# Attention front end: value projection computed feature-major and transposed on the tensor engine, dedicated q_diag storage zeroed once, and a new order for query staging and early convolution taps

A Trainium2 kernel in raw Bass, reviewed for correctness before it was run.

## The reference

~~~python
import math
import jax, jax.numpy as jnp
from jax import lax
import numpy as np
D_MODEL = 1024
BATCH = 1
SEQ = 2048
DEPTH = 1
CHUNK = 64
PLE_DIM = 256
CONV_DIM = 512
CONV_WIDTH = 31
N_HEADS = 8
N_KV_HEADS = 2
HEAD_DIM = 64
ATTN_DIM = N_HEADS * HEAD_DIM
KV_DIM = N_KV_HEADS * HEAD_DIM
GROUP = N_HEADS // N_KV_HEADS
WINDOW = 128
WINDOW_CHUNKS = WINDOW // CHUNK
ROPE_THETA = 10000.0
D_FF = 2816
FFN_CONV_WIDTH = 3
N_BRANCHES = 2
EPS = 1e-6
IN_DIM = 2 * CONV_DIM + ATTN_DIM + 2 * KV_DIM + N_BRANCHES * D_MODEL
kernel_name = "hybrid_conformer_swa_sink_gated_block"
def rms_norm(x, g):
    xf = x.astype(jnp.float32)
    y = xf * lax.rsqrt(jnp.mean(xf * xf, axis=-1, keepdims=True) + EPS)
    return (y * g.astype(jnp.float32)).astype(x.dtype)
def layer_norm(x, g, b):
    xf = x.astype(jnp.float32)
    mu = jnp.mean(xf, axis=-1, keepdims=True)
    var = jnp.mean(jnp.square(xf - mu), axis=-1, keepdims=True)
    y = (xf - mu) * lax.rsqrt(var + EPS)
    return (y * g.astype(jnp.float32) + b.astype(jnp.float32)).astype(x.dtype)
def causal_depthwise_conv(x, w, b):
    K, C = w.shape
    y = lax.conv_general_dilated(
        x, w[:, None, :].astype(x.dtype), window_strides=(1,), padding=[(K - 1, 0)],
        dimension_numbers=('NWC', 'WIO', 'NWC'), feature_group_count=C)
    return y + b.astype(x.dtype)
def apply_rope(t, positions):
    half = HEAD_DIM // 2
    inv_freq = ROPE_THETA ** (-jnp.arange(half, dtype=jnp.float32) / half)
    ang = positions.astype(jnp.float32)[..., None] * inv_freq
    cos = jnp.cos(ang)[:, :, None, :]
    sin = jnp.sin(ang)[:, :, None, :]
    tf = t.astype(jnp.float32)
    t1, t2 = tf[..., :half], tf[..., half:]
    return jnp.concatenate([t1 * cos - t2 * sin, t2 * cos + t1 * sin], axis=-1).astype(t.dtype)
def sliding_window_sink_attention(q, k, v, sinks):
    B, S = q.shape[0], q.shape[1]
    nc = S // CHUNK
    qc = q.reshape(B, nc, CHUNK, N_KV_HEADS, GROUP, HEAD_DIM)
    kc = k.reshape(B, nc, CHUNK, N_KV_HEADS, HEAD_DIM)
    vc = v.reshape(B, nc, CHUNK, N_KV_HEADS, HEAD_DIM)
    def band(t):
        pad = jnp.zeros_like(t[:, :WINDOW_CHUNKS - 1])
        tp = jnp.concatenate([pad, t], axis=1)
        return jnp.concatenate([tp[:, j:j + nc] for j in range(WINDOW_CHUNKS)], axis=2)
    kb, vb = band(kc), band(vc)
    scale = HEAD_DIM ** -0.5
    scores = jnp.einsum('bnqhgd,bnkhd->bnhgqk', qc, kb,
                        preferred_element_type=jnp.float32) * scale
    key_chunk = (jnp.arange(nc)[:, None] - (WINDOW_CHUNKS - 1)
                 + jnp.arange(WINDOW)[None, :] // CHUNK)
    valid = (key_chunk >= 0)[None, :, None, None, None, :]
    scores = jnp.where(valid, scores, -jnp.inf)
    sink = sinks.astype(jnp.float32).reshape(1, 1, N_KV_HEADS, GROUP, 1, 1)
    m = jnp.maximum(jnp.max(scores, axis=-1, keepdims=True), sink)
    pr = jnp.exp(scores - m)
    denom = jnp.sum(pr, axis=-1, keepdims=True) + jnp.exp(sink - m)
    pr = (pr / denom).astype(v.dtype)
    out = jnp.einsum('bnhgqk,bnkhd->bnqhgd', pr, vb)
    return out.reshape(B, S, ATTN_DIM)
def _normal(k, shape, scale):
    return jax.random.normal(k, shape, jnp.float32) * scale
def setup_inputs(seed: int = 0) -> dict:
    key = jax.random.key(seed)
    ks = jax.random.split(key, 24)
    L, D = DEPTH, D_MODEL
    gain = lambda k, n: 1.0 + _normal(k, (L, n), 0.05)
    return {
        "x": _normal(ks[0], (BATCH, SEQ, D), 1.0),
        "p": _normal(ks[1], (DEPTH, BATCH, SEQ, PLE_DIM), 1.0),
        "positions": (jnp.arange(SEQ, dtype=jnp.int32)[None, :]
                      + jax.random.randint(ks[2], (BATCH, 1), 0, 1024, dtype=jnp.int32)),
        "g_pre_mix": gain(ks[3], D),
        "w_in": _normal(ks[4], (L, D, IN_DIM), D ** -0.5),
        "conv_dw_w": _normal(ks[5], (L, CONV_WIDTH, CONV_DIM), CONV_WIDTH ** -0.5),
        "conv_dw_b": _normal(ks[6], (L, CONV_DIM), 0.02),
        "conv_ln_g": gain(ks[7], CONV_DIM),
        "conv_ln_b": _normal(ks[8], (L, CONV_DIM), 0.02),
        "w_conv_out": _normal(ks[9], (L, CONV_DIM, D), CONV_DIM ** -0.5),
        "attn_sinks": _normal(ks[10], (L, N_HEADS), 1.0),
        "w_attn_out": _normal(ks[11], (L, ATTN_DIM, D), ATTN_DIM ** -0.5),
        "w_out": _normal(ks[12], (L, D, D), D ** -0.5),
        "g_post_mix": gain(ks[13], D),
        "g_pre_ffn": gain(ks[14], D),
        "w_up": _normal(ks[15], (L, D, 2 * D_FF), D ** -0.5),
        "ffn_dw_w": _normal(ks[16], (L, FFN_CONV_WIDTH, D_FF), FFN_CONV_WIDTH ** -0.5),
        "ffn_dw_b": _normal(ks[17], (L, D_FF), 0.02),
        "w_down": _normal(ks[18], (L, D_FF, D), D_FF ** -0.5),
        "g_post_ffn": gain(ks[19], D),
        "w_ple": _normal(ks[20], (L, PLE_DIM, D), PLE_DIM ** -0.5),
        "w_ple_gate": _normal(ks[21], (L, D, D), D ** -0.5),
    }
def reference(x, p, positions, g_pre_mix, w_in, conv_dw_w, conv_dw_b, conv_ln_g, conv_ln_b,
              w_conv_out, attn_sinks, w_attn_out, w_out, g_post_mix, g_pre_ffn, w_up,
              ffn_dw_w, ffn_dw_b, w_down, g_post_ffn, w_ple, w_ple_gate):
    B, S, D = x.shape
    h = x
    split_at = [2 * CONV_DIM, 2 * CONV_DIM + ATTN_DIM, 2 * CONV_DIM + ATTN_DIM + KV_DIM,
                2 * CONV_DIM + ATTN_DIM + 2 * KV_DIM]
    for i in range(DEPTH):
        u = rms_norm(h, g_pre_mix[i])
        z = u @ w_in[i]
        z_glu, q, k, v, z_gate = jnp.split(z, split_at, axis=-1)
        a, b = jnp.split(z_glu, 2, axis=-1)
        c = a * jax.nn.sigmoid(b)
        c = causal_depthwise_conv(c, conv_dw_w[i], conv_dw_b[i])
        c = jax.nn.silu(layer_norm(c, conv_ln_g[i], conv_ln_b[i]))
        y_conv = c @ w_conv_out[i]
        q = apply_rope(q.reshape(B, S, N_HEADS, HEAD_DIM), positions)
        k = apply_rope(k.reshape(B, S, N_KV_HEADS, HEAD_DIM), positions)
        v = v.reshape(B, S, N_KV_HEADS, HEAD_DIM)
        y_attn = sliding_window_sink_attention(q, k, v, attn_sinks[i]) @ w_attn_out[i]
        gates = jax.nn.sigmoid(z_gate).reshape(B, S, N_BRANCHES, D)
        y = gates[:, :, 0, :] * y_conv + gates[:, :, 1, :] * y_attn
        h = h + rms_norm(y @ w_out[i], g_post_mix[i])
        u = rms_norm(h, g_pre_ffn[i])
        gate, val = jnp.split(u @ w_up[i], 2, axis=-1)
        gate = causal_depthwise_conv(gate, ffn_dw_w[i], ffn_dw_b[i])
        f = (jax.nn.gelu(gate, approximate=True) * val) @ w_down[i]
        h = h + rms_norm(f, g_post_ffn[i])
        h = h + (p[i] @ w_ple[i]) * jax.nn.sigmoid(h @ w_ple_gate[i])
    return h
_drawn_inputs = setup_inputs
def setup_inputs(seed=0):
    import zlib
    import numpy as np
    out = dict(_drawn_inputs(seed))
    spreads = {}
    factors = {'conv_ln_b': 3.695, 'attn_sinks': 8.0, 'ffn_dw_b': 5.066}
    for name, (base, spread) in spreads.items():
        noise = np.random.default_rng([zlib.crc32(name.encode()), seed]).standard_normal(out[name].shape)
        drawn = base * np.exp(spread * noise) if base else spread * noise
        out[name] = __import__('jax').numpy.asarray(drawn.astype(out[name].dtype))
    for name, factor in factors.items():
        out[name] = (out[name] * factor).astype(out[name].dtype)
    return out
~~~

## The kernel before

This version passed the check below.

Parts that the change does not touch are left out, as marked.

~~~python
from contextlib import ExitStack
import numpy as np
import concourse.bass as bass
from concourse import mybir
F32 = mybir.dt.float32
F32R = mybir.dt.float32r
I32 = mybir.dt.int32
ALU = mybir.AluOpType
ACT = mybir.ActivationFunctionType
AX = mybir.AxisListType
ds = bass.ds
P = 128
D = 1024
SEQ = 2048
T = 512
CHUNKS = SEQ // T
TT = T // P
KD_ = D // P
CONV = 512
NC = CONV // P
TAPS = 31
HALO = TAPS - 1
EARLY = 15
LATE = TAPS - EARLY
TAPS_A, TAPS_B = 6, 10
HEADS = 8
HD = 64
PAIRS = HEADS // 2
CH = 64
SUB = T // CH
FF = 2816
NF = FF // P
F1 = 16
F2 = NF - F1
PLE = 256
NP = PLE // P
EPS = 1e-6
SCALE = HD ** -0.5
SLOTS = 3
B_GLU = 0
B_QKV = B_GLU + 2 * NC
B_GA = B_QKV + PAIRS + 2
B_MRG = B_GA + KD_
B_WO = B_MRG + 2 * KD_
# ... lines 45 to 48 left out
B_WP = B_DN2 + F2 * KD_ // 8
B_PG = B_WP + NP * KD_ // 8
NB = B_PG + KD_
assert NB == 122 and all(b % 2 == 0 for b in (B_QKV, B_GA, B_MRG, B_WO, B_UP1, B_DN1, B_UP2, B_DN2, B_WP, B_PG, NB))
COLS = {}
# ... lines 54 to 59 left out
NCOL = sum(w for _, w in COLS.values())
N_X, N_LN, N_POST, N_PRE, N_PF = range(5)
NORMS = 5
Q_LN, Q_POST, Q_PRE, Q_PF = 0, NC, NC + KD_, NC + 2 * KD_
NQ = NC + 3 * KD_
TWO_PI = 2 * np.pi
# ... lines 66 to 68 left out
MAGIC = 1.5 * 2 ** 23
PI_IN = 3.1415925
def build_kernel(nc, x, p, positions, weights, columns, identity, split_weights, out):
    with ExitStack() as ctx:
# ... lines 73 to 81 left out
        K = 1024
# ... lines 83 to 106 left out
        ffn_halo = sb("ffn_halo", [P, NF, 2], F32)
        k_dup = sb("k_dup", [P, 2, CH + T], F32)
        v_odd = sb("v_odd", [P, TT, P], F32)
        v_even = sb("v_even", [P, TT + 1, P], F32)
        at = region(22 * K)
        junk = sb("junk", [P, D], F32, at + 8 * K)
        u_tmp = sb("u_tmp", [P, 2, T], F32, at + 4 * K)
        qT = sb("qT", [P, PAIRS, T], F32, at)
        cos_t = sb("cos_t", [P, T], F32, at + 8 * K)
        sin_t = sb("sin_t", [P, T], F32, at + 10 * K)
        angle = sb("angle", [P, T], F32, at + 14 * K)
        turns = sb("turns", [P, T], F32, at + 16 * K)
        trig = sb("trig", [P, 2, T], F32, at + 18 * K)
        glu_sg = sb("glu_sg", [P, 2, T], F32, at + 12 * K)
        rope_a = sb("rope_a", [P, 2, T], F32, at + 12 * K)
        rope_b = sb("rope_b", [P, 2, T], F32, at + 16 * K)
        prob = sb("prob", [P, 2, PAIRS, P], F32, at + 8 * K)
        probT = sb("probT", [P, 2, PAIRS, P], F32, at + 12 * K)
        v_cur = sb("v_cur", [P, 2, 2, 2, HD], F32, at + 16 * K)
        q_diag = sb("q_diag", [P, 2, PAIRS, P], F32, at + 18 * K)
        silu_c = sb("silu_c", [P, 2, T], F32, at + 8 * K)
        gate_b = sb("gate_b", [P, 2, T], F32, at)
        part_a = sb("part_a", [P, 2, T], F32, at + 4 * K)
        part_b = sb("part_b", [P, 2, T], F32, at + 8 * K)
        y_tmp = sb("y_tmp", [P, 2, T], F32, at + 12 * K)
        h_tmp = sb("h_tmp", [P, 2, T], F32, at + 12 * K)
        g_in = sb("g_in", [P, 2, 2 + T], F32, at)
        g_conv = sb("g_conv", [P, 2, T], F32, at + 4 * K + 64)
        g_act = sb("g_act", [P, 2, T], F32, at + 8 * K + 64)
        f_val = sb("f_val", [P, 2, T], F32, at + 12 * K + 64)
        f_tmp = sb("f_tmp", [P, 2, T], F32, at + 16 * K + 64)
        ple_sg = sb("ple_sg", [P, 2, T], F32, at)
        ple_t = sb("ple_t", [P, 2, T], F32, at + 4 * K)
        pos_i = sb("pos_i", [P, T], I32)
        ssum = sb("ssum", [P, T], F32)
        sq = sb("sq", [P, 2, T], F32)
        diag = sb("diag", [P, TT, P], F32)
        r_ffn = sb("r_ffn", [P, T], F32)
        ident = sb("ident", [P, P], F32)
        ones = sb("ones", [P, P], F32)
        col = sb("col", [P, NCOL], F32)
        prev_bias = sb("prev_bias", [P, CH], F32)
        x_ss = sb("x_ss", [P, TT], F32)
        n_root = sb("n_root", [P, TT], F32)
        n_var = sb("n_var", [P, TT], F32)
        n_r = sb("n_r", [P, TT], F32)
# ... lines 153 to 160 left out
        ps = ctx.enter_context(nc.psum_tensor("ps", [P, 8, T], F32))
        SMALL, BC = 6, 7
        XT_BANK = 2
        QK_BANK = 2, 3, 0, 1, 4
        V_BANK = 5
        GA_BANK = 2
        SC = 0
        PV = 6
        GB_BANK, CV_BANK, AT_BANK = (0, 2), (1, 3), (4, 5)
        WO_BANK = 0, 2, 6, 7, 1, 3, 4, 5
        DN1_BANK = 4
        DN2_BANK = 4, 5, 0, 1
        PLE_BANK = 2, 3, 4, 5, 0, 1, 2, 3
        PG_BANK = 4, 5, 0, 1, 2, 3, 4, 5
        OT_BANK = 6, 7, 0, 1
        def column(name, i=0):
            first, n = COLS[name]
            return col[:, ds(first + i, 1)] if not isinstance(i, int) else col[:, first + i:first + i + 1]
        def column_range(name):
            first, n = COLS[name]
# ... lines 181 to 183 left out
        def sem(name):
            return ctx.enter_context(nc.semaphore(name))
        const_loaded, x_loaded, pos_loaded, p_loaded, out_stored = map(
            sem, ("const_loaded", "x_loaded", "pos_loaded", "p_loaded", "out_stored"))
        w_loaded = [sem(f"w_loaded_{i}") for i in range(SLOTS)]
        w_stored = [sem(f"w_stored_{i}") for i in range(SLOTS)]
        setup = sem("setup")
        block_done = sem("block_done")
        w_hi_ready = sem("w_hi_ready")
        w_lo_ready = sem("w_lo_ready")
        x_squared = sem("x_squared")
        xt_done, h_loaded, ut_ready, u_hi_ready, u_ready = map(
            sem, ("xt_done", "h_loaded", "ut_ready", "u_hi_ready", "u_ready"))
        root_ready, norm_step, diag_ready, bc_ready = map(sem, ("root_ready", "norm_step", "diag_ready", "bc_ready"))
        sq_ready, ss_added, ss_zeroed, ssum_done = map(sem, ("sq_ready", "ss_added", "ss_zeroed", "ssum_done"))
        trig_step, trig_ready, trig_done = map(sem, ("trig_step", "trig_ready", "trig_done"))
        glu_sig, glu_done, halo_in, conv_tap = map(sem, ("glu_sig", "glu_done", "halo_in", "conv_tap"))
        rope_swapped, rope_step, rope_done, k_halo, v_step, v_ready = map(
            sem, ("rope_swapped", "rope_step", "rope_done", "k_halo", "v_step", "v_ready"))
        q_diag_ready, q_zeroed, v_cur_ready, qk_done, sm_step, sm_ready, exp_done, pn_ready, t_done, pt_ready, pv_done, \
            ao_hi, ao_lo, gate_a_ready = map(sem, (
                "q_diag_ready", "q_zeroed", "v_cur_ready", "qk_done", "sm_step", "sm_ready", "exp_done", "pn_ready", "t_done",
                "pt_ready", "pv_done", "ao_hi", "ao_lo", "gate_a_ready"))
        ln_summed, mean_ready, ln_centred, ln_scaled, silu_ready, c_hi, c_lo = map(
            sem, ("ln_summed", "mean_ready", "ln_centred", "ln_scaled", "silu_ready", "c_hi", "c_lo"))
        gate_b_ready, part_a_ready, merged, yt_ready, y_hi_ready, y_lo_ready, y2_out = map(
            sem, ("gate_b_ready", "part_a_ready", "merged", "yt_ready", "y_hi_ready", "y_lo_ready", "y2_out"))
        mid_step, h_mid, u2_hi, u2_lo, r_ffn_ready = map(sem, ("mid_step", "h_mid", "u2_hi", "u2_lo", "r_ffn_ready"))
        ffn_step, g_in_ready, tap0_ready, conv3_done, gelu_ready, val_read, ft_ready, f_hi_ready, f_lo_ready = map(
            sem, ("ffn_step", "g_in_ready", "tap0_ready", "conv3_done", "gelu_ready", "val_read", "ft_ready",
                  "f_hi_ready", "f_lo_ready"))
        d1_out, d2_acc, pt_done, p_hi, p_lo, ple_out = map(sem, ("d1_out", "d2_acc", "pt_done", "p_hi", "p_lo", "ple_out"))
        pn_step = sem("pn_step")
        h3_step, h3_mid, h3_hi, h3_lo, ple_sig, ple_mul, out_ready, ot_done, os_out = map(
            sem, ("h3_step", "h3_mid", "h3_hi", "h3_lo", "ple_sig", "ple_mul", "out_ready", "ot_done", "os_out"))
        SETUPS = 7
        block = ctx.enter_context(nc.Block())
        @block.sync
        def _(sp):
            sp.dma_start(col[:, :], columns).then_inc(const_loaded, 16)
            sp.dma_start(ident[:, :], identity).then_inc(const_loaded, 16)
            def load_x(token):
                sp.dma_start(x_rows[:, :, :], x[ds(token, T), :].rearrange("(t p) d -> p t d", p=P)).then_inc(x_loaded, 16)
            def load_positions(token):
                sp.dma_start(pos_i[:, :], positions[0:1, ds(token, T)].broadcast_to([P, T])).then_inc(pos_loaded, 16)
            load_x(0)
            load_positions(0)
            def load_block(b, c):
                n = c * NB + b
                slot = n % SLOTS
                if n >= SLOTS:
                    sp.wait_ge(block_done, n - SLOTS + 1)
                    if n - SLOTS < NB:
                        sp.wait_ge(w_stored[slot], (n // SLOTS) * 32)
                if c == 0:
                    sp.dma_start(w_stage[:, slot].rearrange("p k n -> p (k n)"), weights[b]).then_inc(w_loaded[slot], 16)
                else:
                    sp.dma_start(w_hi[:, slot].bitcast(F32).rearrange("p k n -> p (k n)"), split_weights[b, 0]).then_inc(w_loaded[slot], 16)
                    sp.dma_start(w_lo[:, slot].bitcast(F32).rearrange("p k n -> p (k n)"), split_weights[b, 1]).then_inc(w_loaded[slot], 16)
            def store_block(b):
                slot = b % SLOTS
                sp.wait_ge(w_lo_ready, b + 1)
                sp.dma_start(split_weights[b, 0], w_hi[:, slot].bitcast(F32).rearrange("p k n -> p (k n)")).then_inc(w_stored[slot], 16)
                sp.dma_start(split_weights[b, 1], w_lo[:, slot].bitcast(F32).rearrange("p k n -> p (k n)")).then_inc(w_stored[slot], 16)
            for c in range(CHUNKS):
                for b in range(NB):
                    if b == B_UP1:
                        sp.wait_ge(c_lo, c * NC + NC)
                        sp.dma_start(p_rows[:, :, :], p[ds(c * T, T), :].rearrange("(t p) d -> p t d", p=P)).then_inc(p_loaded, 16)
                        load_positions(((c + 1) & (CHUNKS - 1)) * T)
                    if c == 0 and b >= SLOTS - 1:
# ... lines 255 to 267 left out
        def _(act):
# ... lines 269 to 287 left out
            for c in range(0, CHUNKS):
                def split(half, par):
                    b = 2 * half + par
                    if c * NB + b >= 2:
                        act.wait_ge(block_done, c * NB + b - 1)
                    if c > 0 or b >= NB:
                        return
                    act.wait_ge(w_loaded[b % SLOTS], (b // SLOTS + 1) * 16)
                    copy(w_hi[:, b % SLOTS], w_stage[:, b % SLOTS], ACT.Copy).then_inc(w_hi_ready, 1)
                def split_block(b):
                    split(b // 2, b % 2)
                def done(b):
                    act.wait_ge(block_done, c * NB + b + 1)
                def square(q, src, slot):
                    act.wait_ge(ss_added, c * NQ + q + 1)
# ... lines 303 to 305 left out
                def u_tiles(i):
                    for n in range(2):
                        act.wait_ge(ut_ready, c * KD_ + 2 * i + (n + 1))
                        copy(u_hi[:, 2 * i + n], u_tmp[:, n], ACT.Copy).then_inc(u_hi_ready, 1)
                for i in range(0, 2):
                    u_tiles(i)
# ... lines 312 to 318 left out
                act.wait_ge(trig_ready, c * 2 + 2)
                copy(cos_t[:, :], trig[:, 1], ACT.Sin).then_inc(trig_done, 1)
                act.wait_ge(out_stored, c * (16 * KD_) + 16 * KD_)
                split_block(B_GLU + 5)
                for j in range(NC):
                    if j >= 2:
                        split(B_GLU // 2 + j + 1, 0)
                    done(B_GLU + max(2 * j + 1, 3))
                    act.wait_ge(glu_done, c * NC + j + 1)
                    copy(glu_sg[:, j % 2], ps[:, 2 * j + 1], ACT.Sigmoid).then_inc(glu_sig, 1)
                    if j >= 2:
                        split(B_GLU // 2 + j + 1, 1)
                for j in range(PAIRS + 1):
                    split_block(B_QKV + j + 2)
                    done(B_QKV + j)
                    if j == 0:
                        act.wait_ge(trig_done, c * 2 + 2)
                    if j >= 2:
                        act.wait_ge(rope_done, c * (PAIRS + 1) + j - 1)
                    for q in range(4):
                        last = copy(rope_b[32 * q:32 * q + 32, j % 2], ps[32 * (q ^ 1):32 * (q ^ 1) + 32, QK_BANK[j]],
                                    ACT.Copy)
                    last.then_inc(rope_swapped, 1)
                def attend_q(i):
                    for s in range(2):
                        now = ds(2 * CH * i + CH * s, CH)
                        copy(q_diag[0:CH, s, :, 0:CH], qT[0:CH, :, now], ACT.Copy)
                        copy(q_diag[CH:P, s, :, CH:P], qT[CH:P, :, now], ACT.Copy).then_inc(q_diag_ready, 1)
                act.wait_ge(rope_done, (c + 1) * (PAIRS + 1))
                act.wait_ge(q_zeroed, c + 1)
                attend_q(0)
                split_block(B_GA + 1)
                done(B_QKV + PAIRS + 1)
                v_new = four(ps[:, V_BANK])
                copy(v_even[CH:P, 0], v_even[CH:P, TT], ACT.Copy)
                copy(v_odd[:, :, :], v_new, ACT.Copy).then_inc(v_step, 1)
                act.wait_ge(v_step, c + 1)
                copy(v_even[0:CH, 0:TT], v_new[0:CH], ACT.Copy)
                copy(v_even[CH:P, 1:TT + 1], v_new[CH:P], ACT.Copy).then_inc(v_ready, 1)
                def attend_exp(i):
                    for s in range(2):
                        act.wait_ge(sm_ready, c * SUB + 2 * i + (s + 1))
                        for a in range(PAIRS):
                            copy(prob[:, s, a], ps[:, SC + s, P * a:P * a + P], ACT.Exp, bias=s_neg[:, s, a:a + 1],
                                 scale=SCALE, accum_out=s_den[:, s, a:a + 1])
                        copy(s_sinke[:, s], s_sink[:, s], ACT.Exp).then_inc(exp_done, 1)
                def attend(i, more):
                    for s, v in enumerate((v_even, v_odd)):
                        src = v[:, ds(i, 1)].rearrange("p o (g d) -> p (o g) d", g=2)
                        for twice in range(2):
                            last = copy(v_cur[:, s, :, twice], src, ACT.Copy)
                        last.then_inc(v_cur_ready, 1)
                    if more:
                        attend_q(i + 1)
                    split(B_GA // 2 + i + 1, 0)
                    split(B_GA // 2 + i + 1, 1)
                    for s in range(2):
                        act.wait_ge(t_done, c * SUB + 2 * i + (s + 1))
                        copy(probT[:, s], four(ps[:, PV + s]), ACT.Copy).then_inc(pt_ready, 1)
                    for s in range(2):
                        copy(gate_a[:, 2 * i + s], ps[:, GA_BANK + s], ACT.Sigmoid).then_inc(gate_a_ready, 1)
                    for s in range(2):
# ... lines 381 to 383 left out
                        copy(ca_hi[0:CH, NC:, now], ao[0:CH, :, 0:CH], ACT.Copy)
                        copy(ca_hi[CH:P, NC:, now], ao[CH:P, :, CH:P], ACT.Copy).then_inc(ao_hi, 1)
                    if more:
                        attend_exp(i + 1)
                act.wait_ge(v_ready, c + 1)
                attend_exp(0)
                for i in range(0, SUB // 2 - 1):
# ... lines 391 to 409 left out
                for j in range(NC):
# ... lines 411 to 414 left out
                    act.wait_ge(silu_ready, c * NC + j + 1)
                    copy(ca_hi[:, j], silu_c[:, j % 2], ACT.Copy).then_inc(c_hi, 1)
                    if j == 1:
                        split_block(B_MRG + 5)
                def merge_y(i):
                    for n in range(2):
                        act.wait_ge(yt_ready, c * KD_ + 2 * i + (n + 1))
                        copy(y_hi[:, 2 * i + n], y_tmp[:, n], ACT.Copy).then_inc(y_hi_ready, 1)
                split_block(B_MRG + 6)
                merge_y(0)
# ... lines 425 to 437 left out
                def out_projection(j):
                    done(B_WO + max(j, 3))
                    square(Q_POST + j, ps[:, WO_BANK[j]], j % 2)
                    copy(acc[:, j], ps[:, WO_BANK[j]], ACT.Copy).then_inc(y2_out, 1)
                for b in range(2, 6):
                    split_block(B_WO + b)
# ... lines 444 to 474 left out
                act.wait_ge(bc_ready, c * NORMS + N_PRE + 1)
                copy(r_ffn[:, :], ps[:, BC], ACT.Copy).then_inc(r_ffn_ready, 1)
                split_block(B_UP1 + 5)
                def up(i, n, first_block, first_tile, splits=True):
# ... lines 479 to 488 left out
                    act.wait_ge(ft_ready, item)
                    copy(f_hi[:, 2 * i + (first_tile % F1 + n)], f_tmp[:, n], ACT.Copy).then_inc(f_hi_ready, 1)
                up(0, 0, B_UP1, 0, splits=False)
                split_block(B_UP1 + 6)
# ... lines 493 to 499 left out
                for i in range(0, KD_ // 2):
                    for n in range(2):
                        split(B_DN1 // 2 + 2 * i + (n + 1), 0)
                        split(B_DN1 // 2 + 2 * i + (n + 1), 1)
                        copy(acc[:, 2 * i + n], ps[:, DN1_BANK + n], ACT.Copy).then_inc(d1_out, 1)
                for k in range(NP):
                    act.wait_ge(pt_done, c * NP + k + 1)
                    copy(f_hi[:, F1 - NP + k], ps[:, PV + k], ACT.Copy).then_inc(p_hi, 1)
                for i in range(0, F2 // 2):
                    for n in range(2):
# ... lines 510 to 519 left out
                for j in range(6):
                    if j == 0:
                        split(B_WP // 2 + 1, 0)
                    done(B_WP + j // 4)
                    copy(ple[:, j], ps[:, PLE_BANK[j]], ACT.Copy).then_inc(ple_out, 1)
                def h3_tiles(i):
                    for n in range(2):
                        act.wait_ge(h3_mid, c * KD_ + 2 * i + (n + 1))
                        copy(y_hi[:, 2 * i + n], h[:, 2 * i + n], ACT.Copy).then_inc(h3_hi, 1)
                h3_tiles(0)
                split(B_PG // 2, 1)
# ... lines 531 to 535 left out
                for j in range(6, KD_):
                    copy(ple[:, j], ps[:, PLE_BANK[j]], ACT.Copy).then_inc(ple_out, 1)
                def ple_gate(j):
                    done(B_PG + max(j, 3))
                    act.wait_ge(out_ready, c * KD_ + j + 1)
                    copy(ple_sg[:, j % 2], ps[:, PG_BANK[j]], ACT.Sigmoid).then_inc(ple_sig, 1)
                def out_rows(f):
                    act.wait_ge(ot_done, c * KD_ + f + 1)
                    copy(ple[:, f], ps[:, OT_BANK[f % 4]], ACT.Copy).then_inc(os_out, 1)
                    act.wait_ge(os_out, c * KD_ + f + 5)
                    act.dma_start(out[ds(c * T, T), P * f:P * f + P].rearrange("(t p) d -> p t d", p=P),
# ... lines 547 to 574 left out
        def _(pe):
            pe.wait_ge(const_loaded, 32)
            pe.wait_ge(setup, SETUPS)
            for c in range(0, CHUNKS):
                def ready(b):
                    if c == 0:
                        pe.wait_ge(w_lo_ready, b + 1)
                    else:
                        n = c * NB + b
                        slot = n % SLOTS
                        first = -(-(NB - slot) // SLOTS)
                        pe.wait_ge(w_loaded[slot], 16 * first + 32 * (n // SLOTS + 1 - first))
                def product(bank, b, kk, hi, lo, start, stop):
                    slot = (c * NB + b) % SLOTS
                    nc.tensor.matmul(bank, w_hi[:, slot, kk], hi, start=start, stop=False)
                    nc.tensor.matmul(bank, w_hi[:, slot, kk], lo, start=False, stop=False)
                    return nc.tensor.matmul(bank, w_lo[:, slot, kk], hi, start=False, stop=stop)
                def full_block(b, bank, hi, lo, between=None):
                    ready(b)
                    for k in range(8):
                        if k == 4 and between is not None:
                            between()
                        last = product(ps[:, bank], b, k, hi[:, k], lo[:, k], k == 0, k == 7)
                    last.then_inc(block_done, 1)
                def four_by_tile(b, banks, hi, lo, hi_there, lo_there):
                    for k in range(8):
# ... lines 601 to 611 left out
                        if k % 2 == 1:
                            last.then_inc(block_done, 1)
                def token_sums(n, q_end):
                    pe.wait_ge(ss_added, c * NQ + (q_end + 2))
                    for t in range(TT):
                        last = nc.tensor.matmul(ps[:, SMALL, t:t + 1], ssum[:, P * t:P * t + P], ones[:, 0:1],
                                                start=True, stop=True)
                    last.then_inc(ssum_done, 1)
                def spread(n):
                    pe.wait_ge(diag_ready, c * NORMS + (n + 1))
                    nc.tensor.matmul(ps[:, BC], ones[:, :], diag[:, :, :].rearrange("p t n -> p (t n)"),
                                     start=True, stop=True).then_inc(bc_ready, 1)
                pe.wait_ge(x_loaded, c * 16 + 16)
                pe.wait_ge(ple_sig, c * KD_ + 2)
                for f in range(KD_):
                    if f >= 4:
                        pe.wait_ge(h_loaded, c * KD_ + f - 3)
                    for t in range(TT):
                        last = nc.tensor.transpose(ps[:, XT_BANK + f % 4, P * t:P * t + P], x_rows[:, t, P * f:P * f + P], ident[:, :])
                    last.then_inc(xt_done, 1)
                pe.wait_ge(os_out, c * KD_ + 4)
                spread(N_X)
                pe.wait_ge(h_loaded, c * KD_ + KD_)
                four_by_tile(B_GLU, (0, 1, 2, 3), u_hi, u_lo, u_hi_ready, u_ready)
                for b in range(4, 8):
                    full_block(B_GLU + b, b, u_hi, u_lo)
                for j in range(PAIRS + 1):
                    glu_tile = QK_BANK[j] // 2
                    pe.wait_ge(glu_done, c * NC + (glu_tile + 3))
                    full_block(B_QKV + j, QK_BANK[j], u_hi, u_lo)
                ready(B_QKV + PAIRS + 1)
                v_slot = (c * NB + B_QKV + PAIRS + 1) % SLOTS
                for t in range(TT):
                    tok = slice(P * t, P * t + P)
                    for k in range(8):
                        nc.tensor.matmul(ps[:, V_BANK, tok], u_hi[:, k, tok], w_hi[:, v_slot, k], start=(k == 0), stop=False)
                        nc.tensor.matmul(ps[:, V_BANK, tok], u_lo[:, k, tok], w_hi[:, v_slot, k], start=False, stop=False)
                        last = nc.tensor.matmul(ps[:, V_BANK, tok], u_hi[:, k, tok], w_lo[:, v_slot, k], start=False, stop=(k == 7))
                last.then_inc(block_done, 1)
                pe.wait_ge(rope_done, c * (PAIRS + 1) + 4)
                def scores(i):
                    for s in range(2):
                        pe.wait_ge(q_diag_ready, c * SUB + 2 * i + (s + 1))
                        for a in range(PAIRS):
                            lhs = q_diag[:, s, a]
                            g = a // 2
                            if s == 0:
                                nc.tensor.matmul(ps[:, SC, P * a:P * a + CH], lhs, k_dup[:, g, ds(2 * CH * i + CH, CH)],
                                                 start=True, stop=True)
                                last = nc.tensor.matmul(ps[:, SC, P * a + CH:P * a + P], lhs, k_dup[:, g, ds(2 * CH * i, CH)],
                                                        start=True, stop=True)
                            else:
                                last = nc.tensor.matmul(ps[:, SC + 1, P * a:P * a + P], lhs,
                                                        k_dup[:, g, ds(2 * CH * i + CH, 2 * CH)], start=True, stop=True)
                        last.then_inc(qk_done, 1)
                def attend(i, more):
                    for n in range(2):
                        ready(B_GA + 2 * i + n)
                        pe.wait_ge(gate_a_ready, c * KD_ + 2 * i + (n + 1))
                        for k in range(8):
                            last = product(ps[:, GA_BANK + n], B_GA + 2 * i + n, k, u_hi[:, k], u_lo[:, k], k == 0, k == 7)
                        last.then_inc(block_done, 1)
                    for s in range(2):
                        pe.wait_ge(pn_ready, c * SUB + 2 * i + (s + 1))
                        pe.wait_ge(ao_lo, c * SUB + 2 * i + (s + 1))
                        for a in range(PAIRS):
                            last = nc.tensor.transpose(ps[:, PV + s, P * a:P * a + P], prob[:, s, a], ident[:, :])
                        last.then_inc(t_done, 1)
                    if more:
                        scores(i + 1)
                    for s in range(2):
                        pe.wait_ge(pt_ready, c * SUB + 2 * i + (s + 1))
                        pe.wait_ge(v_cur_ready, c * SUB + 2 * i + (s + 1))
                        for a in range(PAIRS):
                            last = nc.tensor.matmul(ps[:, PV + s, P * a:P * a + P],
                                                    v_cur[:, s, a // 2].rearrange("p t d -> p (t d)"), probT[:, s, a],
                                                    start=True, stop=True)
                        last.then_inc(pv_done, 1)
                scores(0)
                for i in range(0, SUB // 2 - 1):
                    attend(i, True)
                attend(SUB // 2 - 1, False)
                def attention_outs(i, b):
                    ready(b)
                    for n in range(2):
                        pe.wait_ge(merged, c * KD_ + 2 * i + (n + 1))
                        for k in range(NC):
                            last = product(ps[:, AT_BANK[n]], b, NC * n + k, ca_hi[:, NC + k], ca_lo[:, NC + k],
                                           k == 0, k == NC - 1)
                    last.then_inc(block_done, 1)
                def conv_outs(i, b):
                    ready(b)
                    pe.wait_ge(merged, c * KD_ + 2 * i + 2)
                    for k in range(NC):
                        pe.wait_ge(c_lo, c * NC + (k + 1))
                        for n in range(2):
                            last = product(ps[:, CV_BANK[n]], b, 2 * k + n, ca_hi[:, k], ca_lo[:, k], k == 0, k == NC - 1)
                    last.then_inc(block_done, 1)
                def conv_mean():
                    pe.wait_ge(ao_lo, c * SUB + (SUB + 2))
                    pe.wait_ge(ln_summed, c * (NC - 1) + NC - 1)
                    nc.tensor.matmul(ps[:, BC], ones[:, :], ssum[:, :], start=True, stop=True).then_inc(mean_ready, 1)
                full_block(B_MRG, GB_BANK[0], u_hi, u_lo)
                pe.wait_ge(gate_a_ready, c * KD_ + (KD_ + 2))
                full_block(B_MRG + 1, GB_BANK[1], u_hi, u_lo, between=conv_mean)
# ... lines 717 to 752 left out
                for i in range(0, KD_ // 2):
                    for n in range(2):
                        pe.wait_ge(d1_out, c * KD_ + 2 * i + (n + 1))
                        for k in range(F1):
# ... lines 757 to 760 left out
                            if k % 8 == 7:
                                last.then_inc(block_done, 1)
                pe.wait_ge(p_loaded, c * 16 + 16)
                for k in range(NP):
# ... lines 765 to 771 left out
                for j in range(KD_):
# ... lines 773 to 776 left out
                    for k in range(F2):
# ... lines 778 to 783 left out
                        if q % 8 == 7:
                            last.then_inc(block_done, 1)
                def ple_out_tile(j):
                    if j == 0:
# ... lines 788 to 792 left out
                    for k in range(NP):
# ... lines 794 to 797 left out
                        if q % 8 == 7:
                            last.then_inc(block_done, 1)
                for j in range(6):
                    if j == 3:
# ... lines 802 to 830 left out
        def _(dve):
            V = nc.vector
# ... lines 833 to 879 left out
            for c in range(0, CHUNKS):
                def done(b):
                    dve.wait_ge(block_done, c * NB + b + 1)
                def zero_sum(which):
                    V.memset(ssum[:, :], 0.0).then_inc(ss_zeroed, 1)
# ... lines 885 to 908 left out
                def tap(j, t, count, beside):
# ... lines 910 to 914 left out
                    else:
                        dve.wait_ge(conv_tap, c * (NC * TAPS) + (count - beside + 1))
                        V.scalar_tensor_tensor(dst, src, column("conv_w", t + j * TAPS), dst, ALU.mult,
                                               ALU.add).then_inc(conv_tap, 1)
                def early_taps(pair, first, end):
                    for t in range(first, end):
                        for n in range(2):
                            tap(2 * pair + n, t, 2 * (pair * EARLY + t) + n, 2)
                def glu(pair):
                    for j in (2 * pair, 2 * pair + 1):
                        dve.wait_ge(glu_sig, c * NC + j + 1)
                        V.tensor_tensor(conv_in[:, j, HALO:], ps[:, 2 * j], glu_sg[:, j % 2], ALU.mult).then_inc(glu_done, 1)
                    dve.wait_ge(glu_done, c * NC + 2 * pair + 4)
                dve.wait_ge(glu_sig, c * NC + 1)
                V.tensor_copy(conv_in[:, :, 0:HALO], conv_halo[:, :, :]).then_inc(halo_in, 1)
                dve.wait_ge(halo_in, c + 1)
                glu(0)
                early_taps(0, 0, EARLY)
                glu(1)
                V.tensor_copy(conv_halo[:, :, :], conv_in[:, :, T:])
                dve.wait_ge(trig_done, c * 2 + 2)
                V.tensor_copy(k_dup[:, :, 0:CH], k_dup[:, :, T:T + CH]).then_inc(k_halo, 1)
                dve.wait_ge(k_halo, c + 1)
                for j in range(PAIRS + 1):
                    early_taps(1, min(EARLY, 4 * j), min(EARLY, 4 * j + 4))
                    if j == PAIRS:
                        V.memset(q_diag[:, :, :, :], 0.0).then_inc(q_zeroed, 1)
                    at = (c * (PAIRS + 1) + j) * 2
                    done(B_QKV + j)
                    dve.wait_ge(rope_swapped, c * (PAIRS + 1) + j + 1)
                    V.tensor_tensor(rope_a[:, j % 2], ps[:, QK_BANK[j]], cos_t[:, :], ALU.mult).then_inc(rope_step, 1)
                    V.tensor_tensor(rope_b[:, j % 2], rope_b[:, j % 2], sin_t[:, :], ALU.mult).then_inc(rope_step, 1)
                    dve.wait_ge(rope_step, at + 2)
                    if j < PAIRS:
                        V.tensor_tensor(qT[:, j], rope_a[:, j % 2], rope_b[:, j % 2], ALU.add).then_inc(rope_done, 1)
                    else:
                        for g in range(2):
                            for to in range(2):
                                last = V.tensor_tensor(k_dup[CH * to:CH * to + CH, g, CH:], rope_a[CH * g:CH * g + CH, j % 2],
                                                       rope_b[CH * g:CH * g + CH, j % 2], ALU.add)
                        last.then_inc(rope_done, 1)
                    dve.wait_ge(rope_done, c * (PAIRS + 1) + j + 1)
                def score_maxima(i):
                    first = i == 0
                    step = [0 if first else 1]
                    def link(ins):
                        step[0] += 1
                        ins.then_inc(sm_step, 1)
                        dve.wait_ge(sm_step, c * (SUB // 2 * 4 + 1) + i * 4 + step[0])
                    for s in range(2):
                        scores = four(ps[:, SC + s])
                        dve.wait_ge(qk_done, c * SUB + 2 * i + (s + 1))
                        if s == 0 and first:
                            link(V.tensor_tensor(scores[:, :, CH:], scores[:, :, CH:],
                                                 prev_bias[:, :].unsqueeze(1).broadcast_to([P, PAIRS, CH]), ALU.add))
                            V.memset(prev_bias[:, :], 0.0)
                        link(V.tensor_reduce(s_max[:, s], scores, AX.X, ALU.max))
# ... lines 972 to 974 left out
                def attend(i, more):
# ... lines 976 to 1000 left out
                    if more:
                        taps(TAPS_B, LATE)
                        dve.wait_ge(conv_tap, c * (NC * TAPS) + NC * EARLY + i * LATE + LATE)
                score_maxima(0)
                for i in range(0, SUB // 2 - 1):
# ... lines 1006 to 1203 left out
def column_array(g_pre_mix, conv_dw_w, conv_dw_b, conv_ln_g, conv_ln_b, g_post_mix, g_pre_ffn, ffn_dw_w, ffn_dw_b,
# ... lines 1205 to 1212 left out
    parts = {
# ... lines 1214 to 1217 left out
        "inv_freq": np.tile(inv_freq, P // half)[:, None], "sin_sign": sign[:, None],
# ... lines 1219 to 1221 left out
def kernel(x, p, positions, g_pre_mix, w_in, conv_dw_w, conv_dw_b, conv_ln_g, conv_ln_b, w_conv_out, attn_sinks,
# ... lines 1223 to 1238 left out
    args = {k: nc.dram_tensor(f"in_{k}", a.shape, mybir.dt.from_np(a.dtype), kind="ExternalInput").ap()
            for k, a in arrays.items()}
    split_weights = nc.dram_tensor("split_weights", (NB, 2, P, 8 * P), F32, kind="Internal").ap()
    out = nc.dram_tensor("out_h", (SEQ, D), F32, kind="ExternalOutput").ap()
# ... lines 1243 to 1246 left out
~~~

## The change

The value projection becomes an ordinary weight-stationary block with 512-wide moving operands. Its feature-major result is copied to `v_feat` and turned back into token rows by four tensor-engine transposes. `q_diag` gets its own storage, so its off-diagonal zeros are written once rather than per chunk. The first query blocks are staged before the key tile arrives, and the early convolution taps are moved around the rope steps so that scores can start sooner.

~~~diff
--- before.py
+++ after.py
@@ -122,9 +122,8 @@
         rope_b = sb("rope_b", [P, 2, T], F32, at + 16 * K)
         prob = sb("prob", [P, 2, PAIRS, P], F32, at + 8 * K)
         probT = sb("probT", [P, 2, PAIRS, P], F32, at + 12 * K)
         v_cur = sb("v_cur", [P, 2, 2, 2, HD], F32, at + 16 * K)
-        q_diag = sb("q_diag", [P, 2, PAIRS, P], F32, at + 18 * K)
         silu_c = sb("silu_c", [P, 2, T], F32, at + 8 * K)
         gate_b = sb("gate_b", [P, 2, T], F32, at)
         part_a = sb("part_a", [P, 2, T], F32, at + 4 * K)
         part_b = sb("part_b", [P, 2, T], F32, at + 8 * K)
@@ -136,8 +135,10 @@
         f_val = sb("f_val", [P, 2, T], F32, at + 12 * K + 64)
         f_tmp = sb("f_tmp", [P, 2, T], F32, at + 16 * K + 64)
         ple_sg = sb("ple_sg", [P, 2, T], F32, at)
         ple_t = sb("ple_t", [P, 2, T], F32, at + 4 * K)
+        q_diag = sb("q_diag", [P, 2, PAIRS, P], F32)
+        v_feat = sb("v_feat", [P, T], F32)
         pos_i = sb("pos_i", [P, T], I32)
         ssum = sb("ssum", [P, T], F32)
         sq = sb("sq", [P, 2, T], F32)
         diag = sb("diag", [P, TT, P], F32)
@@ -197,10 +198,10 @@
         root_ready, norm_step, diag_ready, bc_ready = map(sem, ("root_ready", "norm_step", "diag_ready", "bc_ready"))
         sq_ready, ss_added, ss_zeroed, ssum_done = map(sem, ("sq_ready", "ss_added", "ss_zeroed", "ssum_done"))
         trig_step, trig_ready, trig_done = map(sem, ("trig_step", "trig_ready", "trig_done"))
         glu_sig, glu_done, halo_in, conv_tap = map(sem, ("glu_sig", "glu_done", "halo_in", "conv_tap"))
-        rope_swapped, rope_step, rope_done, k_halo, v_step, v_ready = map(
-            sem, ("rope_swapped", "rope_step", "rope_done", "k_halo", "v_step", "v_ready"))
+        rope_swapped, rope_step, rope_done, k_halo, v_out, vt_done, v_step, v_ready = map(
+            sem, ("rope_swapped", "rope_step", "rope_done", "k_halo", "v_out", "vt_done", "v_step", "v_ready"))
         q_diag_ready, q_zeroed, v_cur_ready, qk_done, sm_step, sm_ready, exp_done, pn_ready, t_done, pt_ready, pv_done, \
             ao_hi, ao_lo, gate_a_ready = map(sem, (
                 "q_diag_ready", "q_zeroed", "v_cur_ready", "qk_done", "sm_step", "sm_ready", "exp_done", "pn_ready", "t_done",
                 "pt_ready", "pv_done", "ao_hi", "ao_lo", "gate_a_ready"))
@@ -327,29 +328,32 @@
                     act.wait_ge(glu_done, c * NC + j + 1)
                     copy(glu_sg[:, j % 2], ps[:, 2 * j + 1], ACT.Sigmoid).then_inc(glu_sig, 1)
                     if j >= 2:
                         split(B_GLU // 2 + j + 1, 1)
+                def attend_q(i):
+                    for s in range(2):
+                        now = ds(2 * CH * i + CH * s, CH)
+                        copy(q_diag[0:CH, s, :, 0:CH], qT[0:CH, :, now], ACT.Copy)
+                        copy(q_diag[CH:P, s, :, CH:P], qT[CH:P, :, now], ACT.Copy).then_inc(q_diag_ready, 1)
                 for j in range(PAIRS + 1):
                     split_block(B_QKV + j + 2)
+                    if j == PAIRS:
+                        act.wait_ge(rope_done, c * (PAIRS + 1) + PAIRS)
+                        act.wait_ge(q_zeroed, 1)
+                        attend_q(0)
                     done(B_QKV + j)
                     if j == 0:
                         act.wait_ge(trig_done, c * 2 + 2)
-                    if j >= 2:
+                    if 2 <= j < PAIRS:
                         act.wait_ge(rope_done, c * (PAIRS + 1) + j - 1)
                     for q in range(4):
                         last = copy(rope_b[32 * q:32 * q + 32, j % 2], ps[32 * (q ^ 1):32 * (q ^ 1) + 32, QK_BANK[j]],
                                     ACT.Copy)
                     last.then_inc(rope_swapped, 1)
-                def attend_q(i):
-                    for s in range(2):
-                        now = ds(2 * CH * i + CH * s, CH)
-                        copy(q_diag[0:CH, s, :, 0:CH], qT[0:CH, :, now], ACT.Copy)
-                        copy(q_diag[CH:P, s, :, CH:P], qT[CH:P, :, now], ACT.Copy).then_inc(q_diag_ready, 1)
-                act.wait_ge(rope_done, (c + 1) * (PAIRS + 1))
-                act.wait_ge(q_zeroed, c + 1)
-                attend_q(0)
                 split_block(B_GA + 1)
                 done(B_QKV + PAIRS + 1)
+                copy(v_feat[:, :], ps[:, V_BANK], ACT.Copy).then_inc(v_out, 1)
+                act.wait_ge(vt_done, c + 1)
                 v_new = four(ps[:, V_BANK])
                 copy(v_even[CH:P, 0], v_even[CH:P, TT], ACT.Copy)
                 copy(v_odd[:, :, :], v_new, ACT.Copy).then_inc(v_step, 1)
                 act.wait_ge(v_step, c + 1)
@@ -638,21 +642,15 @@
                 for j in range(PAIRS + 1):
                     glu_tile = QK_BANK[j] // 2
                     pe.wait_ge(glu_done, c * NC + (glu_tile + 3))
                     full_block(B_QKV + j, QK_BANK[j], u_hi, u_lo)
-                ready(B_QKV + PAIRS + 1)
-                v_slot = (c * NB + B_QKV + PAIRS + 1) % SLOTS
-                for t in range(TT):
-                    tok = slice(P * t, P * t + P)
-                    for k in range(8):
-                        nc.tensor.matmul(ps[:, V_BANK, tok], u_hi[:, k, tok], w_hi[:, v_slot, k], start=(k == 0), stop=False)
-                        nc.tensor.matmul(ps[:, V_BANK, tok], u_lo[:, k, tok], w_hi[:, v_slot, k], start=False, stop=False)
-                        last = nc.tensor.matmul(ps[:, V_BANK, tok], u_hi[:, k, tok], w_lo[:, v_slot, k], start=False, stop=(k == 7))
-                last.then_inc(block_done, 1)
+                full_block(B_QKV + PAIRS + 1, V_BANK, u_hi, u_lo)
                 pe.wait_ge(rope_done, c * (PAIRS + 1) + 4)
                 def scores(i):
                     for s in range(2):
                         pe.wait_ge(q_diag_ready, c * SUB + 2 * i + (s + 1))
+                        if i == 0 and s == 0:
+                            pe.wait_ge(rope_done, (c + 1) * (PAIRS + 1))
                         for a in range(PAIRS):
                             lhs = q_diag[:, s, a]
                             g = a // 2
                             if s == 0:
@@ -663,8 +661,13 @@
                             else:
                                 last = nc.tensor.matmul(ps[:, SC + 1, P * a:P * a + P], lhs,
                                                         k_dup[:, g, ds(2 * CH * i + CH, 2 * CH)], start=True, stop=True)
                         last.then_inc(qk_done, 1)
+                def value_rows():
+                    pe.wait_ge(v_out, c + 1)
+                    for t in range(TT):
+                        last = nc.tensor.transpose(ps[:, V_BANK, P * t:P * t + P], v_feat[:, P * t:P * t + P], ident[:, :])
+                    last.then_inc(vt_done, 1)
                 def attend(i, more):
                     for n in range(2):
                         ready(B_GA + 2 * i + n)
                         pe.wait_ge(gate_a_ready, c * KD_ + 2 * i + (n + 1))
@@ -687,8 +690,9 @@
                                                     v_cur[:, s, a // 2].rearrange("p t d -> p (t d)"), probT[:, s, a],
                                                     start=True, stop=True)
                         last.then_inc(pv_done, 1)
                 scores(0)
+                value_rows()
                 for i in range(0, SUB // 2 - 1):
                     attend(i, True)
                 attend(SUB // 2 - 1, False)
                 def attention_outs(i, b):
@@ -935,10 +939,9 @@
                 dve.wait_ge(trig_done, c * 2 + 2)
                 V.tensor_copy(k_dup[:, :, 0:CH], k_dup[:, :, T:T + CH]).then_inc(k_halo, 1)
                 dve.wait_ge(k_halo, c + 1)
                 for j in range(PAIRS + 1):
-                    early_taps(1, min(EARLY, 4 * j), min(EARLY, 4 * j + 4))
-                    if j == PAIRS:
+                    if j == PAIRS - 1 and c == 0:
                         V.memset(q_diag[:, :, :, :], 0.0).then_inc(q_zeroed, 1)
                     at = (c * (PAIRS + 1) + j) * 2
                     done(B_QKV + j)
                     dve.wait_ge(rope_swapped, c * (PAIRS + 1) + j + 1)
@@ -953,8 +956,11 @@
                                 last = V.tensor_tensor(k_dup[CH * to:CH * to + CH, g, CH:], rope_a[CH * g:CH * g + CH, j % 2],
                                                        rope_b[CH * g:CH * g + CH, j % 2], ALU.add)
                         last.then_inc(rope_done, 1)
                     dve.wait_ge(rope_done, c * (PAIRS + 1) + j + 1)
+                    if j < PAIRS - 1:
+                        early_taps(1, 4 * j, 4 * j + 4)
+                early_taps(1, 4 * (PAIRS - 1), EARLY)
                 def score_maxima(i):
                     first = i == 0
                     step = [0 if first else 1]
                     def link(ins):
~~~

## The check

The check is the build for the chip, then a run in the instruction-level simulator with its race detector on. The run must end, and the outputs must be finite and agree with the reference within bounds. The ways it can end:

A. it passes
B. a data race: two accesses to the same memory (SBUF, PSUM or DRAM) that nothing orders, a PSUM bank conflict among them
C. a semaphore race: a wait that different increments can meet, or an increment or clear that is not ordered with a wait and can change what the wait sees
D. deadlock or hang: instructions wait on each other for ever, whether the build finds the cycle, the simulator stops, or the run times out
E. NaN or inf turns up in an output or on the way
F. wrong values: finite, but they differ from the reference by more than the check allows
G. a read of memory that was never written or still holds another tile's data, or an access out of bounds
H. the build refuses the kernel: no space, an operand or instruction that the hardware rules do not allow, or a check of the builder such as low-precision accumulation
I. the chip stops the program with an error

## The review, before the run

**Rope handshake on ACT.** The old wait on `(c + 1) * (PAIRS + 1)` is gone from ACT.
- `attend_q(0)` reads the four `qT` pairs. It now waits for `rope_done` at `c * 5 + 4`, which is exactly tiles 0 to 3.
- At `j == 4` that same wait covers reuse of `rope_b[:, 0]`, which needs only `c * 5 + 3`. Leaving `j == PAIRS` out of `if 2 <= j < PAIRS` is therefore safe.

**Key tile into scores.** `q_diag_ready` no longer implies that `k_dup` is written. PE now waits for `(c + 1) * (PAIRS + 1)` in `scores(0)` at `s == 0`, before its first `k_dup` read. The earlier wait for `+ 4` still protects banks 0 and 1, where q tiles 2 and 3 sat.

**Region aliases.**
- `v_cur` (16K to 18K) lies on `rope_b[:, 0]`, which DVE reads for the key tile.
- ACT writes `v_cur` only after `vt_done`. PE raises `vt_done` after `scores(0)`, which waited for all five rope tiles, so the order holds transitively.
- `prob` over `cos_t`/`sin_t` follows `sm_ready`. `probT` over `rope_a` follows `t_done`.

**q_diag.**
- It has no address argument, as with `pos_i` and `ssum`, so it takes its own memory.
- The memset covers the whole tensor at `c == 0`, `j == 3`. `act.wait_ge(q_zeroed, 1)` matches the single increment and stays satisfied in later chunks.
- `attend_q` writes only the two diagonal blocks, so the zeros survive.
- Reuse in the next chunk follows the previous `scores(3)` through `qk_done`, `sm_ready` and later `block_done` waits.

**Bank 5.**
- GLU block 5 was read by the sigmoid for tile 2. The key block waits for `glu_done` at `c * 4 + 5`. The visible waits show two priming increments, so this means tile 2 is finished. The value block follows in PE order.
- ACT reads the bank after `done(B_QKV + PAIRS + 1)` and raises `v_out`. PE waits for `v_out` before transposing, and ACT waits for `vt_done` before reading `v_new`.
- While ACT reads bank 5, PE can write only banks 0 and 1, then 2 and 3. The Trainium skill's PSUM page makes same-bank, same-quadrant overlap the hazard, and none arises here.
- `attention_outs` reaches bank 5 only after `v_cur_ready`, which follows ACT's last read.

**v_feat reuse.** ACT's next write comes a chunk later, after it has already waited on `vt_done` for the previous transposes.

**Values.**
- `full_block` computes w.T @ u, giving [feature, token]. Each 128-wide transpose gives [token, feature] at the same offset as before.
- The hi/lo products are the same three.
- Fp32 transposes against `ident` are already used for `x_rows` and `prob`. All 512 columns of `v_feat` are written before being read.

**Counts.**
- The value block still adds one to `block_done`.
- `v_out` and `vt_done` each add one per chunk, against waits of `c + 1`.
- `q_diag_ready` remains 8 per chunk.
- Early taps for pair 1 are 0–3, 4–7, 8–11, then 12–14. That is still 15 per tile in the same order, so the `conv_tap` thresholds hold.

**Deadlock.**
- ACT at `j == 4` needs rope tile 3. DVE can finish it because ACT raised that tile's `rope_swapped` in the previous trip, and the memset precedes it on DVE.
- ACT then raises `rope_swapped` for the key tile, and DVE finishes the key rope with no taps in between.
- PE needs only the value block, `q_diag_ready`, `rope_done` and `v_out`. ACT raises `v_out` before it blocks on `vt_done`.
- `split_block(B_GA + 1)` waits for the value block, which PE issues before any of these new waits. No cycle appears.

**Limits.** About 100 semaphores are in use, against the 256 on the core, of which some are reserved. SBUF grows by 4 KiB for `q_diag` and 2 KiB for `v_feat` per partition, while the 22K region does not shrink. The hidden allocations include large buffers, so the total cannot be summed here. This deserves the least trust. A hidden second user of `q_zeroed` would be the next worry, but nothing visible points to one.

Chances: A 0.87, B 0.04, C 0.01, D 0.02, E 0.01, F 0.01, G 0.01, H 0.03, I 0.00.

Forecast: A

## The result

The version passed the check. It also gave the right result on a Trainium2 chip.

## An earlier try

An earlier version of this change failed with a data race:

~~~text
RaceCondition: Single-core race (core 0)
WRITE(q_diag_87) without proper synchronization with prior op WRITE(rope_b_83) which is Activation instruction #46, but this WRITE is only synchronized with Activation instructions through #44.
Prior Instruction I-2331 : ACT Activation wait:S[rope_done]>=2 out=[dt.float32@rope_b_83_set+512:[[1024, 32], [1, 512]]] in=[dt.float32@ps_set+131584:[[4096, 32], [1, 512]], 0, 1, 0] func=ActivationFunctionType.Copy 
Current Instruction I-20152 : DVE Memset out=[dt.float32@q_diag_87_set:[[1024, 128], [1, 1024]]] mode=Const constant=0  update:S[q_zeroed]++1
~~~

From that version to this one:

~~~diff
--- before.py
+++ after.py
@@ -117,32 +117,32 @@
         angle = sb("angle", [P, T], F32, at + 14 * K)
         turns = sb("turns", [P, T], F32, at + 16 * K)
         trig = sb("trig", [P, 2, T], F32, at + 18 * K)
         glu_sg = sb("glu_sg", [P, 2, T], F32, at + 12 * K)
         rope_a = sb("rope_a", [P, 2, T], F32, at + 12 * K)
         rope_b = sb("rope_b", [P, 2, T], F32, at + 16 * K)
         prob = sb("prob", [P, 2, PAIRS, P], F32, at + 8 * K)
         probT = sb("probT", [P, 2, PAIRS, P], F32, at + 12 * K)
         v_cur = sb("v_cur", [P, 2, 2, 2, HD], F32, at + 16 * K)
-        q_diag = sb("q_diag", [P, 2, PAIRS, P], F32, at + 18 * K)
         silu_c = sb("silu_c", [P, 2, T], F32, at + 8 * K)
         gate_b = sb("gate_b", [P, 2, T], F32, at)
         part_a = sb("part_a", [P, 2, T], F32, at + 4 * K)
         part_b = sb("part_b", [P, 2, T], F32, at + 8 * K)
         y_tmp = sb("y_tmp", [P, 2, T], F32, at + 12 * K)
         h_tmp = sb("h_tmp", [P, 2, T], F32, at + 12 * K)
         g_in = sb("g_in", [P, 2, 2 + T], F32, at)
         g_conv = sb("g_conv", [P, 2, T], F32, at + 4 * K + 64)
         g_act = sb("g_act", [P, 2, T], F32, at + 8 * K + 64)
         f_val = sb("f_val", [P, 2, T], F32, at + 12 * K + 64)
         f_tmp = sb("f_tmp", [P, 2, T], F32, at + 16 * K + 64)
         ple_sg = sb("ple_sg", [P, 2, T], F32, at)
         ple_t = sb("ple_t", [P, 2, T], F32, at + 4 * K)
+        q_diag = sb("q_diag", [P, 2, PAIRS, P], F32)
         v_feat = sb("v_feat", [P, T], F32)
         pos_i = sb("pos_i", [P, T], I32)
         ssum = sb("ssum", [P, T], F32)
         sq = sb("sq", [P, 2, T], F32)
         diag = sb("diag", [P, TT, P], F32)
         r_ffn = sb("r_ffn", [P, T], F32)
         ident = sb("ident", [P, P], F32)
         ones = sb("ones", [P, P], F32)
         col = sb("col", [P, NCOL], F32)
@@ -332,19 +332,19 @@
                 def attend_q(i):
                     for s in range(2):
                         now = ds(2 * CH * i + CH * s, CH)
                         copy(q_diag[0:CH, s, :, 0:CH], qT[0:CH, :, now], ACT.Copy)
                         copy(q_diag[CH:P, s, :, CH:P], qT[CH:P, :, now], ACT.Copy).then_inc(q_diag_ready, 1)
                 for j in range(PAIRS + 1):
                     split_block(B_QKV + j + 2)
                     if j == PAIRS:
                         act.wait_ge(rope_done, c * (PAIRS + 1) + PAIRS)
-                        act.wait_ge(q_zeroed, c + 1)
+                        act.wait_ge(q_zeroed, 1)
                         attend_q(0)
                     done(B_QKV + j)
                     if j == 0:
                         act.wait_ge(trig_done, c * 2 + 2)
                     if 2 <= j < PAIRS:
                         act.wait_ge(rope_done, c * (PAIRS + 1) + j - 1)
                     for q in range(4):
                         last = copy(rope_b[32 * q:32 * q + 32, j % 2], ps[32 * (q ^ 1):32 * (q ^ 1) + 32, QK_BANK[j]],
                                     ACT.Copy)
@@ -934,19 +934,19 @@
                 dve.wait_ge(halo_in, c + 1)
                 glu(0)
                 early_taps(0, 0, EARLY)
                 glu(1)
                 V.tensor_copy(conv_halo[:, :, :], conv_in[:, :, T:])
                 dve.wait_ge(trig_done, c * 2 + 2)
                 V.tensor_copy(k_dup[:, :, 0:CH], k_dup[:, :, T:T + CH]).then_inc(k_halo, 1)
                 dve.wait_ge(k_halo, c + 1)
                 for j in range(PAIRS + 1):
-                    if j == PAIRS - 1:
+                    if j == PAIRS - 1 and c == 0:
                         V.memset(q_diag[:, :, :, :], 0.0).then_inc(q_zeroed, 1)
                     at = (c * (PAIRS + 1) + j) * 2
                     done(B_QKV + j)
                     dve.wait_ge(rope_swapped, c * (PAIRS + 1) + j + 1)
                     V.tensor_tensor(rope_a[:, j % 2], ps[:, QK_BANK[j]], cos_t[:, :], ALU.mult).then_inc(rope_step, 1)
                     V.tensor_tensor(rope_b[:, j % 2], rope_b[:, j % 2], sin_t[:, :], ALU.mult).then_inc(rope_step, 1)
                     dve.wait_ge(rope_step, at + 2)
                     if j < PAIRS:
                         V.tensor_tensor(qT[:, j], rope_a[:, j % 2], rope_b[:, j % 2], ALU.add).then_inc(rope_done, 1)
~~~

## Which parts matter

Each of these was run through the same check:

- the change without its part at lines 336 to 352 (from `if j >= 2:`) of the kernel before: failed with a data race ("RaceCondition: Single-core race (core 0) / WRITE(q_diag_100) without proper synchronization with prior op READ(q_diag_100) which is PE instruction #371, but this WRITE is only synchronized with PE instructions through #345. / Prior Instruction I-5815 :  PE Matmult out=[dt.float32@ps_set+64:[[4096, 128], [1, 64]]] in=[dt.float32@k_dup_70_set:[[1152, 128], [1, 64]], dt.float32@q_diag_100_set:[[1024, 128], [1, 128]]] start_tensor_calc=True stop_tensor_calc=True tile_size=(128, 128) tile_position=(0, 0) ")
- the change without its part at lines 642 to 655 (from `ready(B_QKV + PAIRS + 1)`) of the kernel before: failed with a data race ("RaceCondition: Single-core race (core 0) / WRITE(k_dup_70) without proper synchronization with prior op READ(k_dup_70) which is PE instruction #444, but this WRITE is only synchronized with PE instructions through #345. / Prior Instruction I-5867 :  PE Matmult out=[dt.float32@ps_set+128:[[4096, 128], [1, 64]]] in=[dt.float32@k_dup_70_set+64:[[1152, 128], [1, 64]], dt.float32@q_diag_100_set+128:[[1024, 128], [1, 128]]] start_tensor_calc=True stop_tensor_calc=True tile_size=(128, 128) tile_position=(0, 0) ")

## Why

The version holds because two orders that the old code got from the old positions of its steps are now replaced by explicit means: one by new storage, one by a new wait. The new round trip through bank 5 has two waits of its own. An earlier try and the two runs with a part left out each lacked some lines of the change, and each failed.

**`q_diag` has its own memory.**
- `rope_b` starts at `at + 16 * K` and each of its two slots is 2 KiB, so slot 1 fills 18K to 20K. The old `q_diag` started at `at + 18 * K`.
- At trip 4 the old memset was safe: slot 1 was last used in trip 3, and DVE had just waited for `rope_done`.
- The change moves the memset to trip 3, ahead of that trip's `rope_swapped` wait.
- The earlier try kept the 18K address and raced. The prior write has `rope_done]>=2` and output `rope_b_83_set+512`. From `c * (PAIRS + 1) + j - 1` that is chunk 0, `j == 3`, slot 1.
- The dedicated allocation removes the overlap. Without it, the ACT copy and the DVE memset have no order between them.

**Zeros are written once, and the wait asks for the same count in every chunk.**
- `if j == PAIRS - 1 and c == 0:` gives a single increment, and `act.wait_ge(q_zeroed, 1)` matches it.
- After that, `attend_q` is the only visible writer of the new storage, and it writes only the two diagonal blocks, so the zeros survive all chunks.
- Keeping `c + 1` in that wait would ask for 2 in chunk 1, which never comes. Not run.

**Scores wait for keys.**
- `q_diag_ready` now fires before the key tile is rotated. The added `pe.wait_ge(rope_done, (c + 1) * (PAIRS + 1))` puts DVE's `k_dup` write before the PE read.
- The run without lines 642 to 655 lost this wait and the new value block. It failed on WRITE(`k_dup`) after a PE read.
- That read has output offset 128, `k_dup` offset 64 and `q_diag` offset 128, so it is `scores(0)`, `s == 0`, `a == 1`.
- The counts agree. Chunk 0 has 32 transposes, 1 spread, 192 GLU matmuls and 120 for queries and keys, 345 in all. This takes the partly hidden `four_by_tile` as 96. The old value block adds 96, and the third score matmul is #444.
- The write was ordered only through #345, the key block's last matmul. The printed lines do not name the writer; the reading that fits is DVE's key-tile write, which nothing then kept ahead of the PE read.

**`attend_q(0)` runs once per chunk, early.**
- The run without lines 336 to 352 failed on WRITE(`q_diag`) after PE #371.
- With the new value block, 345 + 24 + 2 is 371: the second score matmul of `scores(0)` in chunk 0.
- The printed lines do not name the writer. The reading that fits is that the old `attend_q(0)` came back beside the new one and rewrote `q_diag` without waiting for `qk_done`.

**Bank 5 round trip.**
- ACT copies the bank to `v_feat` and raises `v_out`. PE waits for it and then transposes into the same bank. ACT waits for `vt_done` before reading `v_new`.
- Each semaphore gains one per chunk against `c + 1`. Dropping either wait alone was not run.

**Counts that had to stay.**
- Pair 1's early taps are 4 + 4 + 4 + 3, which is 15 per tile.
- The value block still adds one to `block_done`.
- The ACT wait `c * (PAIRS + 1) + PAIRS` covers all four query tiles and also the reuse of `rope_b[:, 0]`.

**Not settled.** No run isolates the tap order, `v_out`, `vt_done` or the once-only memset. Both partial runs removed several lines together, so neither proves a single line. Nothing printed shows whether the change is faster.

## On a chip

A simulator pass alone would leave open how the hand-over of bank 5 between ACT reads and PE writes behaves at real timing; the Trainium skill's PSUM page says that two engines meeting in one bank and quadrant raise an error and can return wrong data. In this case the version also gave the right result on a Trainium2 chip, as the stated result says, but no other chip run or timing is shown.

## The review in hindsight

The forecast of A was right. The deciding step was noticing that "`q_diag_ready` no longer implies that `k_dup` is written" and finding the new PE wait that restores the order. The run without that part failed on exactly that pair, `k_dup` write against score read.

The review also closed bank 5, the tap counts and the single `q_zeroed` increment by number.

One step was right but brief. It settled the storage of `q_diag` with "it takes its own memory" and listed aliases only for `v_cur`, `prob` and `probT`. It did not say why the old address had become unusable: 18K is `rope_b[:, 1]`, and the memset had moved to trip 3, where ACT fills that slot. The earlier try failed there, so the reason would have been worth spelling out, though this version no longer depends on it.

The doubt about SBUF space was fair, since the hidden allocations could not be summed; the build accepted the size.

## What to carry to other kernels

When a step is moved earlier, list what its old position guaranteed, both for the buffers it touches and for later readers who relied on its semaphore. Here one moved memset ran into an aliased buffer in the earlier try, and one early ready signal stopped covering the keys.

For a buffer placed by address in a shared region, recompute byte ranges against every neighbour at the new trip. For a write made once, check that each wait on it asks for no more than the increments it gives, and that no later write to the same bytes destroys it.
